# A change to a kernel

A Trainium2 kernel in raw Bass. Each change is traced through the code before it is run; then its result is given, and at the end why.

## The inputs

From the reference program:

~~~python
D_MODEL = 1024
BATCH = 1
SEQ = 512
DEPTH = 2
HEAD_DIM = 64
N_HEADS = D_MODEL // HEAD_DIM
N_KV = 4
HPG = N_HEADS // N_KV
Q_WIDTH = N_HEADS * HEAD_DIM
KV_WIDTH = N_KV * HEAD_DIM
CMP_LEN = 32
CMP_STRIDE = 16
CMP_HIDDEN = 256
SLC_LEN = 64
N_SELECT = 16
NSA_WINDOW = 512
NSA_QBLK = 64
NSA_IN = Q_WIDTH + 6 * KV_WIDTH + 3 * N_HEADS
NSA_SPLITS = (Q_WIDTH, Q_WIDTH + KV_WIDTH, Q_WIDTH + 2 * KV_WIDTH, Q_WIDTH + 3 * KV_WIDTH,
              Q_WIDTH + 4 * KV_WIDTH, Q_WIDTH + 5 * KV_WIDTH, Q_WIDTH + 6 * KV_WIDTH)
SWA_WINDOW = 128
SWA_QBLK = 128
N_BUCKETS = 32
MAX_DISTANCE = 128
N_EXPERTS = 16
N_GROUPS = 4
EXPERTS_PER_GROUP = N_EXPERTS // N_GROUPS
TOP_K = 2
D_EXPERT = 256
N_A_LAYERS = max(1, DEPTH // 2)
N_B_LAYERS = DEPTH - N_A_LAYERS
ALPHA = (2.0 * DEPTH) ** 0.25
BETA = (8.0 * DEPTH) ** -0.25
LN_EPS = 1e-5
NEG = -1e30
ATTN_SCALE = HEAD_DIM ** -0.5
kernel_name = 'nsa_swa_sink_yoco_grouped_moe'
_drawn_inputs = setup_inputs
def setup_inputs(seed: int = 0) -> dict:
    key = jax.random.key(seed)
    ks = jax.random.split(key, 24)
    D = D_MODEL
    nrm = lambda k, shape, s: jax.random.normal(k, shape, jnp.float32) * s
    return {
        'x': nrm(ks[0], (BATCH, SEQ, D), 1.0),
        'c': nrm(ks[1], (BATCH, D), 1.0),
        'nsa_w_in': nrm(ks[2], (N_A_LAYERS, D, NSA_IN), D ** -0.5),
        'cmp_k_w1': nrm(ks[3], (N_A_LAYERS, CMP_LEN * HEAD_DIM, CMP_HIDDEN), (CMP_LEN * HEAD_DIM) ** -0.5),
        'cmp_k_w2': nrm(ks[4], (N_A_LAYERS, CMP_HIDDEN, HEAD_DIM), CMP_HIDDEN ** -0.5),
        'cmp_v_w1': nrm(ks[5], (N_A_LAYERS, CMP_LEN * HEAD_DIM, CMP_HIDDEN), (CMP_LEN * HEAD_DIM) ** -0.5),
        'cmp_v_w2': nrm(ks[6], (N_A_LAYERS, CMP_HIDDEN, HEAD_DIM), CMP_HIDDEN ** -0.5),
        'cmp_k_pos': nrm(ks[7], (N_A_LAYERS, CMP_LEN, HEAD_DIM), 0.1),
        'cmp_v_pos': nrm(ks[8], (N_A_LAYERS, CMP_LEN, HEAD_DIM), 0.1),
        'nsa_w_out': nrm(ks[9], (N_A_LAYERS, Q_WIDTH, D), Q_WIDTH ** -0.5 * BETA),
        'swa_w_q': nrm(ks[10], (N_B_LAYERS, D, Q_WIDTH), D ** -0.5),
        'swa_sinks': nrm(ks[11], (N_B_LAYERS, N_HEADS), 0.5),
        'swa_w_out': nrm(ks[12], (N_B_LAYERS, Q_WIDTH, D), Q_WIDTH ** -0.5 * BETA),
        'shared_w_kv': nrm(ks[13], (D, 2 * KV_WIDTH), D ** -0.5),
        'rel_bias': nrm(ks[14], (N_BUCKETS, N_HEADS), 0.5),
        'router_w': nrm(ks[15], (D, N_EXPERTS), D ** -0.5),
        'router_b': nrm(ks[16], (N_EXPERTS,), 0.01),
        'moe_w_gate': nrm(ks[17], (DEPTH, N_EXPERTS, D, D_EXPERT), D ** -0.5),
        'moe_w_up': nrm(ks[18], (DEPTH, N_EXPERTS, D, D_EXPERT), D ** -0.5),
        'moe_w_down': nrm(ks[19], (DEPTH, N_EXPERTS, D_EXPERT, D), D_EXPERT ** -0.5 * BETA),
        'ada_w': nrm(ks[20], (DEPTH, D, 6 * D), 0.1 * D ** -0.5),
        'ada_b': nrm(ks[21], (DEPTH, 6 * D), 0.02),
        'ln_g': 1.0 + nrm(ks[22], (DEPTH, 2, D), 0.02),
        'ln_b': nrm(ks[23], (DEPTH, 2, D), 0.02),
    }
def setup_inputs(seed=0):
    import zlib
    import numpy as np
    out = dict(_drawn_inputs(seed))
    spreads = {}
    factors = {'cmp_k_pos': 14.961, 'swa_sinks': 8.0}
    for name, (base, spread) in spreads.items():
        noise = np.random.default_rng([zlib.crc32(name.encode()), seed]).standard_normal(out[name].shape)
        drawn = base * np.exp(spread * noise) if base else spread * noise
        out[name] = __import__('jax').numpy.asarray(drawn.astype(out[name].dtype))
    for name, factor in factors.items():
        out[name] = (out[name] * factor).astype(out[name].dtype)
    return out
~~~

## The kernel

This version passes the check below. Parts that the changes do not touch are left out, as marked.

~~~python
from contextlib import ExitStack
import concourse.bass as bass
import numpy as np
from concourse import mybir
F32 = mybir.dt.float32
ALU = mybir.AluOpType
ACT = mybir.ActivationFunctionType
AX = mybir.AxisListType
P = 128
D = 1024
T = 512
KD = D // P
NT = T // P
NH, NG, HD = 16, 4, 64
HPG = NH // NG
# ... lines 16 to 21 left out
N_EXP, D_EXP = 16, 256
EPG = 4
NE_GRP = N_EXP // EPG
# ... lines 25 to 32 left out
RING = 3
# ... lines 34 to 64 left out
def build(nc, t):
    with ExitStack() as ctx:
# ... lines 67 to 73 left out
        O = sb("O", [P, NT, D])
# ... lines 75 to 77 left out
        WORK = sb("WORK", [P, 6144])
# ... lines 79 to 127 left out
        silu = WORK[:, 0:512].rearrange("p (b n) -> p b n", b=2)
        hmid = WORK[:, 512:1024].rearrange("p (b n) -> p b n", b=2)
# ... lines 130 to 145 left out
        for layer in range(2):
# ... lines 147 to 169 left out
        evac = {"A": sem("evac_act"), "D": sem("evac_dve")}
# ... lines 171 to 183 left out
        items = {}
# ... lines 185 to 191 left out
        item("wq0", 2, NG)
# ... lines 193 to 195 left out
        SLOTS = RING + 1
        ROUNDS = N_EXP // SLOTS
        before_experts = {0: list(loaded)}
        for n in range(SLOTS):
            loaded[n] += 48 * ROUNDS
        item("wkv", 0)
        item("wq1", 1, NG)
# ... lines 203 to 206 left out
        def slot(name):
            s = items[name][0]
            return ring[:, s, :]
        def wait_item(eng, name):
            s, before = items[name]
# ... lines 212 to 218 left out
        names = ("qproj qt bias_even bias_odd score logit expo turn pte_act pte_dve pv cscore cshift cexp cprob cturn "
                 "cpt cpv comb heads").split()
# ... lines 221 to 226 stand in the diff
        ln_norm = [sem(f"ln_norm{n}") for n in range(4)]
        ln_gain = [sem(f"ln_gain{n}") for n in range(4)]
# ... lines 229 to 235 left out
        U = [2 * NT, NT]
# ... lines 237 to 241 left out
        def _(sp):
            def load(name, dst, src, after=None):
                if after is not None:
                    for s, v in after:
                        sp.wait_ge(s, v)
                sp.dma_start(dst, src).then_inc(landed[items[name][0]], 16)
# ... lines 248 to 257 left out
            def used(names):
                out = []
                for n in names:
                    if isinstance(n, tuple):
                        out.append(n)
# ... lines 263 to 268 stand in the diff
            n = 0
            for layer in range(2):
# ... lines 271 to 279 left out
            for n, name in enumerate(first_items):
                after_ = release[first_items[n - RING]] if n >= RING else None
                if name.startswith("ada"):
                    ada_item(0, int(name[5]), int(name[7]), after_)
                elif name in ("kcvc", "ksvs", "kwvw"):
                    b = {"kcvc": 0, "ksvs": 1, "kwvw": 2}[name]
                    matrix(name, win[:, c0 + 2 * b * KVW:c0 + 2 * (b + 1) * KVW], after_)
                else:
                    matrix(name, t["cmp_k_w1" if name == "w1k" else "cmp_v_w1"][0], after_)
                if name == "ada0.0.2":
                    sp.dma_start(X[:, :, :], t["x"].rearrange("o (i p) n -> p (o i) n", p=P)).then_inc(x_in, 16)
                if name in ("kcvc", "kwvw"):
                    c = 1 if name == "kcvc" else 2
                    sp.wait_ge(product, stage[f"ada0.{c - 1}"][-1] + 1)
                    sp.dma_start(adab, t["ada_b"][0:1, c * PART:(c + 1) * PART]).then_inc(adab_in, 16)
            def attention_loads(layer):
                S = A[layer]
                wq = win[:, 0:QW] if layer == 0 else t["swa_w_q"][0]
                name = f"wq{layer}"
                dst = slot(name)[:, 0:KD * KVW].rearrange("p (k n) -> p k n", k=KD)
# ... lines 300 to 313 stand in the diff
            for s, v in release[[n for n in first_items if items[n][0] == 2][-1]]:
                sp.wait_ge(s, v)
            sp.wait_ge(toeplitz, 32)
            sp.wait_ge(product, stage["cmp"][-1] + 1)
            for e in "AD":
                sp.wait_ge(evac[e], max(nth[j] for j in range(stage["cmp"][-1] + 1) if jobs[j] == e))
            attention_loads(0)
            for n, name in enumerate(next_items):
                s = items[name][0]
# ... lines 323 to 335 stand in the diff
                    ada_item(1, c, q, after_)
                else:
                    b = int(name[-1])
                    matrix(name, t["nsa_w_out"][0][:, b * 512:(b + 1) * 512], after_)
            def norm_params(n):
                layer, sub = n // 2, n % 2
                sp.dma_start(lng, t["ln_g"][layer, sub:sub + 1, :].to_broadcast([P, D])).then_inc(ln_in, 16)
                sp.dma_start(lnb, t["ln_b"][layer, sub:sub + 1, :].to_broadcast([P, D])).then_inc(ln_in, 16)
            def expert_load(layer, s, e):
                dst = ring[:, s, :] if s < RING else KTV[:, :]
                for j, w in enumerate(("moe_w_gate", "moe_w_up")):
                    sp.dma_start(dst[:, j * 2048:(j + 1) * 2048].rearrange("p (k n) -> p k n", k=KD),
                                 t[w][layer][bass.ds(e, 1)].rearrange("o (k p) n -> p (o k) n", p=P))\
                        .then_inc(landed[s], 16)
                sp.dma_start(dst[:, 4096:6144].rearrange("p (k n) -> p k n", k=2),
                             t["moe_w_down"][layer][bass.ds(e, 1)].rearrange("o (k p) n -> p (o k) n", p=P))\
                    .then_inc(landed[s], 16)
            def expert_loads(layer):
                for s in range(SLOTS):
# ... lines 355 to 379 stand in the diff
                sp.dma_start(t["out"][0, i * P:(i + 1) * P, :], X[:, i, :]).then_inc(stored, 16)
            sp.wait_ge(stored, 16 * NT)
        @block.gpsimd
        def _(pool):
# ... lines 384 to 402 left out
            pool.dma_start(routb[:, :], t["router_b"].rearrange("(o n) -> o n", o=1).to_broadcast([P, N_EXP])).then_inc(small_in, 16)
            pool.dma_start(nsink[:, :], t["swa_sinks"].to_broadcast([P, NH])).then_inc(small_in, 16)
            wait_evacuated(pool, "bias")
# ... lines 406 to 408 left out
            for src, dst, n, row in ((scratch_back, bias_back, T, 640), (scratch_near, bias_near, 2 * WINDOW, 384)):
                shifted = bass.AP(tensor=src.tensor, offset=P - 1, ap=[[row, NH], [-1, P], [1, n]])
                pool.dma_start(dst, shifted).then_inc(toeplitz, 16)
            def heads(layer):
# ... lines 413 to 419 stand in the diff
                            nc.gpsimd.tensor_tensor(o, v[:, :, 0, :], v[:, :, 1, :], ALU.add).then_inc(S["heads"], 1)
                        else:
                            nc.gpsimd.tensor_copy(o, osc[:, 0:NT, :]).then_inc(S["heads"], 1)
# ... lines 423 to 431 left out
            heads(0)
            norm(0)
            norm(1)
            heads(1)
# ... lines 436 to 438 left out
        def _(pe):
# ... lines 440 to 459 left out
            def turn(name, rows):
# ... lines 461 to 486 left out
            for j, (o, n) in zip(stage["bias"], ((BACK, 512), (BACK + 512, 128), (NEAR, 384))):
                mm(bank(j)[0:NH, 0:n], relb[:, :], OH[:, o:o + n], True, True).then_inc(product, 1)
# ... lines 489 to 529 left out
            for name, src in (("w1k", KC2), ("w1v", VC2)):
                for m in range(2):
                    j = next(js)
                    wait_bank(pe, j)
                    for k in range(CK):
                        last = mm(bank(j)[:, 0:NG * NC], as_matrix(name, 256, CK)[:, k, m * P:(m + 1) * P],
# ... lines 536 to 540 left out
            for m in range(2):
                last = mm(bank(j)[0:HD, 0:NG * NC], w2[:, 0, m, :], hid[:, 0, m, 0:NG * NC], m == 0, m == 1)
            last.then_inc(product, 1)
            wait_bank(pe, jv)
            for g in range(NG):
# ... lines 546 to 549 left out
            def attention(layer):
                S = A[layer]
                n_units = HPG * U[layer]
                w = slot(f"wq{layer}")[:, 0:KD * KVW].rearrange("p (k n) -> p k n", k=KD)
                s, before = items[f"wq{layer}"]
                with pe.Fori(0, NG) as g:
# ... lines 556 to 571 stand in the diff
                        last.then_inc(S["turn"], 1)
# ... lines 573 to 581 stand in the diff
                                      V[:, b, k0 // P + k, bass.ds(g * HD, HD)], k == 0, k == ext // P - 1)
# ... lines 583 to 600 stand in the diff
                                              KC[:, bass.ds(g, 1), :].rearrange("p o n -> p (o n)"), True, True)
                                last.then_inc(S["cscore"], 1)
                            scores(u)
# ... lines 604 to 618 stand in the diff
                                          VC[0:NC, bass.ds(g * HD, HD)], True, True)
# ... lines 620 to 629 stand in the diff
                for i in range(NT):
# ... lines 631 to 639 left out
            def route(layer):
                pe.wait_ge(ln_done[2 * layer], NT)
                turn(f"hf{layer}", X)
# ... lines 643 to 645 left out
                for i in range(NT):
                    for k in range(KD):
                        last = mm(bank(j)[:, i * N_EXP:(i + 1) * N_EXP], HT[:, k, i * P:(i + 1) * P], routw[:, k, :],
                                  k == 0, k == KD - 1)
                last.then_inc(product, 1)
            def experts(layer):
                S = M[layer]
                R = SLOTS
                n_units = R * NT
                wait_evacuated(pe, f"rout{layer}")
                with pe.Fori(0, ROUNDS) as r:
# ... lines 657 to 659 left out
                    for u in range(n_units + 2):
                        if u < n_units:
                            s, i = divmod(u, NT)
# ... lines 663 to 691 stand in the diff
                                    last = mm(ps[4 + 2 * (v % 2) + b][:, :], hmidT[:, v % 2, k, :],
                                              w[:, k, b * 512:(b + 1) * 512], k == 0, k == 1)
                            last.then_inc(S["down"], 1)
            def wait_all(last):
                for e in "AD":
# ... lines 697 to 710 stand in the diff
            by_columns(stage["kv"][0:2], as_matrix("wkv"), (0, P), XTk)
# ... lines 712 to 719 left out
        def _(act):
# ... lines 721 to 723 left out
            def copy(out, j, src, scale=1.0):
                arrived(j)
                nc.scalar.activation(out, src, ACT.Copy, scale=scale).then_inc(evac["A"], 1)
            def mine(name):
                return [(n, j) for n, j in enumerate(stage[name]) if jobs[j] == "A"]
            (_, j), = mine("cond")
            arrived(j)
            nc.scalar.activation(cond[:, :], bank(j)[:, 0:KD], ACT.Silu).then_inc(evac["A"], 1)
            for i, j in mine("biasc"):
                copy(BC[:, i, :, :].rearrange("p n h -> p (n h)"), j, bank(j)[:, 0:NC * NH], -1.0)
            for b, j in mine("pos"):
                copy(posT[:, b, :], j, bank(j)[:, 0:CK])
            def modulated(name, layer, sub):
                for k, j in mine(name):
                    arrived(j)
                    nc.scalar.activation(HT[:, k, :], bank(j)[:, :], ACT.Identity,
                                         bias=adaC[:, layer, 2 * sub, k:k + 1],
                                         scale=adaC[:, layer, 2 * sub + 1, k:k + 1]).then_inc(evac["A"], 1)
            def ada_rows(layer, c):
                for n, j in mine(f"ada{layer}.{c}"):
                    arrived(j)
                    q = n - 1
                    nc.scalar.activation(G[:, layer, c - 1, q * 512:(q + 1) * 512], bank(j)[:, :], ACT.Identity,
                                         bias=ones[:, 0:1]).then_inc(evac["A"], 1)
            wait_evacuated(act, "ada0.0")
            modulated("hT0", 0, 0)
            for n, j in mine("kcvc"):
                arrived(j)
                split_halves(lambda o, i: nc.scalar.activation(o, i, ACT.Copy), KC2 if n < 2 else VC2, n % 2, bank(j)).then_inc(evac["A"], 1)
            act.wait_ge(consts, 3)
            ada_rows(0, 1)
            def keys_values(name, b):
                for n, j in mine(name):
# ... lines 757 to 762 left out
                    last.then_inc(evac["A"], 1)
# ... lines 764 to 767 left out
            nc.scalar.activation(GT[:, :, :].rearrange("p i n -> p (i n)"), bank(j)[:, 0:NT * 3 * NH],
                                 ACT.Sigmoid).then_inc(evac["A"], 1)
            ada_rows(0, 2)
            wait_evacuated(act, "posb")
            for n, j in mine("hid"):
                arrived(j)
                nc.scalar.activation(hid[:, n // 2, n % 2, 0:NG * NC], bank(j)[:, 0:NG * NC], ACT.Gelu_apprx_tanh,
                                     bias=posb[:, n // 2, n % 2:n % 2 + 1]).then_inc(evac["A"], 1)
            def attention(layer):
                S = A[layer]
# ... lines 778 to 784 stand in the diff
                        last.then_inc(S["qt"], 1)
                    for u in range(n_units + LAG - 1):
                        hh, n = divmod(u, U[layer])
# ... lines 788 to 812 stand in the diff
                for i in range(NT):
# ... lines 814 to 816 left out
                    nc.scalar.activation(lnx[:, i % 2, :], X[:, i, :], ACT.Identity, scale=mv[:, i, 2:3],
                                         bias=mv[:, i, 3:4]).then_inc(ln_norm[n], 1)
# ... lines 819 to 822 left out
            def route(layer):
# ... lines 824 to 827 left out
                nc.scalar.activation(rt[:, 0, :, :].rearrange("p i e -> p (i e)"), bank(j)[:, 0:NT * N_EXP],
                                     ACT.Sigmoid).then_inc(evac["A"], 1)
# ... lines 830 to 832 left out
            def experts(layer):
                S = M[layer]
                n_units = SLOTS * NT
# ... lines 836 to 854 stand in the diff
            for c in (1, 2):
# ... lines 856 to 869 left out
        def _(dve):
# ... lines 871 to 907 left out
            for (n, j), (o, w) in zip(mine("bias"), ((0, 512), (512, 128), (640, 384))):
                arrived(j)
                nc.vector.tensor_scalar(biasrow[:, o:o + w], bank(j)[0:NH, 0:w], -1.0, None, ALU.mult).then_inc(evac["D"], 1)
# ... lines 911 to 952 left out
            nc.vector.tensor_copy(KC[:, :, :].rearrange("p g n -> p (g n)"), bank(j)[0:HD, 0:NG * NC]).then_inc(evac["D"], 1)
            arrived(jv)
            nc.vector.tensor_copy(VC[0:NC, :], bank(jv)[0:NC, 0:KVW]).then_inc(evac["D"], 1)
            def attention(layer):
                S = A[layer]
                n_units = HPG * U[layer]
                nu = U[layer]
                per = HPG * (10 if layer == 0 else 3)
                with dve.Fori(0, NG) as g:
# ... lines 962 to 971 stand in the diff
                            nc.vector.tensor_tensor(osc[:, 0:nu, :],
                                                    ps[3][:, 0:nu * HD].rearrange("p (u d) -> p u d", d=HD),
                                                    small[:, 32:32 + nu].unsqueeze(2).to_broadcast([P, nu, HD]),
                                                    ALU.mult).then_inc(S["comb"], 1)
                            return
                        gates = GT[:, :, :].rearrange("p i (b h) -> p i b h", b=3)
                        rs = small[:, 0:nu].rearrange("p (i b) -> p i b", b=2)
                        link(nc.vector.reciprocal(small[:, 0:nu], sums[:, hh % 2, :]))
                        link(nc.vector.tensor_tensor(rs, rs, gates[:, :, 1:3, bass.ds(h, 1)].rearrange("p i b o -> p i (b o)"),
# ... lines 981 to 987 stand in the diff
                    for u in range(n_units + LAG + 1):
                        hh, n = divmod(u, nu)
                        if u >= nu + LAG - 0 and (u - LAG) % nu == 0:
                            combine((u - LAG) // nu - 1)
# ... lines 992 to 999 stand in the diff
                                link(nc.vector.tensor_reduce(small[:, 40:44], Pc[:, :, 0:NC], AX.X, ALU.min))
                                nc.vector.tensor_tensor(Pc[:, :, 0:NC], Pc[:, :, 0:NC],
# ... lines 1002 to 1008 stand in the diff
                                link(nc.vector.reciprocal(small[:, 52:56], small[:, 48:52]))
                                gates = GT[:, :, :].rearrange("p i (b h) -> p i b h", b=3)
                                link(nc.vector.tensor_tensor(small[:, 56:60], small[:, 52:56],
                                                             gates[:, :, 0, bass.ds(g * HPG + hh, 1)].rearrange("p i o -> p (i o)"),
                                                             ALU.mult))
                                nc.vector.tensor_tensor(Pc[:, :, 0:NC], Pc[:, :, 0:NC],
                                                        small[:, 56:60].unsqueeze(2).to_broadcast([P, NT, NC]),
# ... lines 1016 to 1025 stand in the diff
                            nc.vector.tensor_tensor_reduce(logits[:, u % 2, 0:ext], ps[4 + u % 2][:, 0:ext],
# ... lines 1027 to 1041 stand in the diff
            def residual(n, i, b, branch, src_psum):
                x = X[:, i, b * 512:(b + 1) * 512]
# ... lines 1044 to 1077 left out
            def route(layer):
# ... lines 1079 to 1082 left out
                score = rt[:, 5, :, 0:NE_GRP]
# ... lines 1084 to 1090 left out
                link(tt(sbias, s, routb[:, :].unsqueeze(1).to_broadcast([P, NT, N_EXP]), ALU.add))
                link(nc.vector.memset(rank, 0.0))
                first = True
                for a in range(EPG):
                    for b in range(a + 1, EPG):
                        if first:
                            link(tt(score, member(sbias, a), member(sbias, b), ALU.add))
                            first = False
                        else:
                            link(tt(pair, member(sbias, a), member(sbias, b), ALU.add))
                            link(tt(score, score, pair, ALU.max))
# ... lines 1102 to 1105 left out
                link(nc.vector.tensor_reduce(best.rearrange("p i o -> p (i o)"), score, AX.X, ALU.max))
                link(nc.vector.memset(free, 1.0))
                for a in range(NE_GRP):
                    link(tt(hit[:, :, a:a + 1], score[:, :, a:a + 1], best, ALU.is_ge))
# ... lines 1110 to 1117 left out
                tt(moeg[:, :, :], tmp, free.to_broadcast([P, NT, N_EXP]), ALU.mult).then_inc(routed[layer], 1)
                link(nc.vector.memset(O[:, :, :], 0.0))
                dve.wait_ge(routed[layer], 1)
            def experts(layer):
                S = M[layer]
                R = SLOTS
                n_units = R * NT
# ... lines 1125 to 1148 stand in the diff
                        residual(n, i, b, O[:, i, b * 512:(b + 1) * 512], 0)
                    norm_stats(n, i)
# ... lines 1151 to 1157 stand in the diff
            output(0)
            route(0)
            experts(0)
            for k, (n, j) in enumerate([(n, j) for n, j in enumerate(stage["xT1"])]):
                dve.wait_ge(evac["A"], nth[j])
# ... lines 1163 to 1191 left out
~~~

## The check

Each version is built for the chip and then run in the instruction-level simulator with its race detector on. The run must end, and the outputs must be finite and agree with the reference within bounds. A version can fail by a data race, a semaphore race, a deadlock, NaN or inf, wrong values, a read of memory that it has not written, or a refusal by the build. The simulator fills memory that was never written with NaN and refuses most reads of bytes that still belong to an earlier tile.

## Change 1, to the kernel above

~~~diff
--- before.py
+++ after.py
@@ -221,6 +221,7 @@
         A = [{n: sem(f"{n}{layer}") for n in names} for layer in range(2)]
         mnames = "gu silu hmid hturn hmt down accum".split()
         M = [{n: sem(f"m_{n}{layer}") for n in mnames} for layer in range(2)]
+        PRIMED = 1
         ln_var = [sem(f"ln_var{n}") for n in range(4)]
         ln_rstd = [sem(f"ln_rstd{n}") for n in range(4)]
         ln_nb = [sem(f"ln_nb{n}") for n in range(4)]
@@ -263,6 +264,10 @@
                     else:
                         out.append((product, stage[n][-1] + 1))
                 return out
+            for sems in A + M:
+                for n, primed in sems.items():
+                    if not n.startswith("bias"):
+                        sp.sem_inc(primed, PRIMED)
             sp.dma_start(c8, t["c"].rearrange("o (k p) -> (o k) p", p=P)).then_inc(c_in, 16)
             sp.dma_start(adab, t["ada_b"][0:1, 0:PART]).then_inc(adab_in, 16)
             done_ada = {}
@@ -300,14 +305,14 @@
                 width = units[layer][-1][3]
                 table = bias_back if layer == 0 else bias_near
                 with sp.Fori(0, NG) as g:
-                    sp.wait_ge(S["qproj"], g * 2)
+                    sp.wait_ge(S["qproj"], PRIMED + g * 2)
                     sp.dma_start(dst, wq[:, bass.ds(g * KVW, KVW)].rearrange("(k p) n -> p k n", p=P))\
                         .then_inc(landed[items[name][0]], 16)
                     for hh in range(HPG):
                         if hh >= 2:
-                            sp.wait_ge(S["logit"], g * (HPG * U[layer]) + (hh - 1) * U[layer])
+                            sp.wait_ge(S["logit"], PRIMED + g * (HPG * U[layer]) + (hh - 1) * U[layer])
                         else:
-                            sp.wait_ge(S["logit"], g * (HPG * U[layer]))
+                            sp.wait_ge(S["logit"], PRIMED + g * (HPG * U[layer]))
                         sp.dma_start(B[:, hh % 2, 0:width],
                                      table[bass.ds(g * HPG + hh, 1)].rearrange("o p n -> p (o n)"))\
                             .then_inc(S["bias_odd" if hh % 2 else "bias_even"], 16)
@@ -323,13 +328,13 @@
                 if n >= RING:
                     after_ = release[next_items[n - RING]]
                 elif s == 2:
-                    after_ = [(A[0]["qproj"], 2 * NG)]
+                    after_ = [(A[0]["qproj"], PRIMED + 2 * NG)]
                 else:
                     after_ = release[[m for m in first_items if items[m][0] == s][-1]]
                 if name.startswith("ada"):
                     c, q = int(name[5]), int(name[7])
                     if q == 0:
-                        sp.wait_ge(A[0]["heads"], NH)
+                        sp.wait_ge(A[0]["heads"], PRIMED + NH)
                         if c:
                             sp.wait_ge(product, stage[f"ada1.{c - 1}"][-1] + 1)
                         sp.dma_start(adab, t["ada_b"][1:2, c * PART:(c + 1) * PART]).then_inc(adab_in, 16)
@@ -355,25 +360,25 @@
                     expert_load(layer, s, s)
                 with sp.Fori(1, ROUNDS) as r:
                     for s in range(SLOTS):
-                        sp.wait_ge(M[layer]["down"], r * (NT * SLOTS) + NT * (s + 1 - SLOTS))
+                        sp.wait_ge(M[layer]["down"], PRIMED + r * (NT * SLOTS) + NT * (s + 1 - SLOTS))
                         expert_load(layer, s, r * SLOTS + s)
             sp.wait_ge(product, stage["ada1.2"][-1] + 1)
             norm_params(0)
             sp.wait_ge(product, stage["wo0"][-1] + 1)
             expert_loads(0)
-            sp.wait_ge(M[0]["accum"], NT * N_EXP)
+            sp.wait_ge(M[0]["accum"], PRIMED + NT * N_EXP)
             norm_params(1)
-            sp.wait_ge(M[0]["down"], NT * N_EXP)
+            sp.wait_ge(M[0]["down"], PRIMED + NT * N_EXP)
             matrix("wkv", t["shared_w_kv"], None)
             attention_loads(1)
             matrix("wo1.0", t["swa_w_out"][0][:, 0:512], None)
             matrix("wo1.1", t["swa_w_out"][0][:, 512:1024], [(product, stage["kv"][-1] + 1)])
-            sp.wait_ge(A[1]["heads"], NH)
-            sp.wait_ge(A[1]["pv"], NH * U[1])
+            sp.wait_ge(A[1]["heads"], PRIMED + NH)
+            sp.wait_ge(A[1]["pv"], PRIMED + NH * U[1])
             norm_params(2)
             sp.wait_ge(product, stage["wo1"][-1] + 1)
             expert_loads(1)
-            sp.wait_ge(M[1]["accum"], NT * N_EXP)
+            sp.wait_ge(M[1]["accum"], PRIMED + NT * N_EXP)
             norm_params(3)
             for i in range(NT):
                 sp.wait_ge(ln_done[3], i + 1)
@@ -413,7 +418,7 @@
                 S = A[layer]
                 with pool.Fori(0, NG) as g:
                     for hh in range(HPG):
-                        pool.wait_ge(S["comb"], g * HPG + hh + 1)
+                        pool.wait_ge(S["comb"], PRIMED + g * HPG + hh + 1)
                         o = O[:, :, bass.ds((g * HPG + hh) * HD, HD)]
                         if layer == 0:
                             v = osc.rearrange("p (i b) d -> p i b d", b=2)
@@ -556,16 +561,16 @@
                     def scores(u):
                         i, b, k0, ext = units[layer][u % U[layer]]
                         if u >= 2:
-                            pe.wait_ge(S["logit"], g * n_units + u - 1)
+                            pe.wait_ge(S["logit"], PRIMED + g * n_units + u - 1)
                         apart(pe)
                         mm(ps[4 + u % 2][:, 0:ext], QT[:, u // U[layer], i * P:(i + 1) * P],
                            KT[:, b, bass.ds(g, 1), k0:k0 + ext].rearrange("p o t -> p (o t)"), True, True)\
                             .then_inc(S["score"], 1)
                     def turns(u):
                         ext = units[layer][u % U[layer]][3]
-                        pe.wait_ge(S["expo"], g * n_units + u + 1)
+                        pe.wait_ge(S["expo"], PRIMED + g * n_units + u + 1)
                         if u >= 2:
-                            pe.wait_ge(S["pte_act" if u % 2 == 0 else "pte_dve"], g * (n_units // 2) + u // 2)
+                            pe.wait_ge(S["pte_act" if u % 2 == 0 else "pte_dve"], PRIMED + g * (n_units // 2) + u // 2)
                         for k in range(ext // P):
                             last = nc.tensor.transpose(ps[6 + u % 2][:, k * P:(k + 1) * P],
                                                        probs[:, u % 2, k * P:(k + 1) * P], ident[:, :])
@@ -573,9 +578,9 @@
                     def values(u):
                         i, b, k0, ext = units[layer][u % U[layer]]
                         hh, n = divmod(u, U[layer])
-                        pe.wait_ge(S["pte_act" if u % 2 == 0 else "pte_dve"], g * (n_units // 2) + u // 2 + 1)
+                        pe.wait_ge(S["pte_act" if u % 2 == 0 else "pte_dve"], PRIMED + g * (n_units // 2) + u // 2 + 1)
                         if n == 0:
-                            pe.wait_ge(S["comb"], g * HPG + hh)
+                            pe.wait_ge(S["comb"], PRIMED + g * HPG + hh)
                         apart(pe)
                         for k in range(ext // P):
                             last = mm(ps[3][:, n * HD:(n + 1) * HD], probsT[:, u % 2, k * P:(k + 1) * P],
@@ -583,18 +588,18 @@
                         last.then_inc(S["pv"], 1)
                     pe.wait_ge(landed[s], g * 16 + (before + 16))
                     if layer == 0:
-                        pe.wait_ge(S["cpt"], g * HPG)
+                        pe.wait_ge(S["cpt"], PRIMED + g * HPG)
                     for m in range(2):
                         for k in range(KD):
                             last = mm(ps[1 + m][:, :], w[:, k, m * P:(m + 1) * P], HT[:, k, :], k == 0, k == KD - 1)
                         last.then_inc(S["qproj"], 1)
-                    pe.wait_ge(S["qt"], g * 2 + 2)
+                    pe.wait_ge(S["qt"], PRIMED + g * 2 + 2)
                     for u in range(n_units + LAG):
                         hh, n = divmod(u, U[layer])
                         if u < n_units:
                             if layer == 0 and n == 0:
                                 if hh:
-                                    pe.wait_ge(S["cshift"], g * HPG + hh)
+                                    pe.wait_ge(S["cshift"], PRIMED + g * HPG + hh)
                                 apart(pe)
                                 for i in range(NT):
                                     last = mm(ps[1][:, i * NCP:i * NCP + NC], QT[:, hh, i * P:(i + 1) * P],
@@ -604,15 +609,15 @@
                         if 0 <= u - LAG + 1 < n_units:
                             turns(u - LAG + 1)
                         if layer == 0 and n == 5 and u < n_units:
-                            pe.wait_ge(S["cprob"], g * HPG + hh + 1)
+                            pe.wait_ge(S["cprob"], PRIMED + g * HPG + hh + 1)
                             if hh:
-                                pe.wait_ge(S["cpt"], g * HPG + hh)
+                                pe.wait_ge(S["cpt"], PRIMED + g * HPG + hh)
                             for i in range(NT):
                                 last = nc.tensor.transpose(ps[2][0:NC, i * P:(i + 1) * P], Pc[:, i, 0:NC], ident[:, :])
                             last.then_inc(S["cturn"], 1)
                         if layer == 0 and n == 7 and u < n_units:
-                            pe.wait_ge(S["cpt"], g * HPG + hh + 1)
-                            pe.wait_ge(S["comb"], g * HPG + hh)
+                            pe.wait_ge(S["cpt"], PRIMED + g * HPG + hh + 1)
+                            pe.wait_ge(S["comb"], PRIMED + g * HPG + hh)
                             apart(pe)
                             for i in range(NT):
                                 last = mm(ps[0][:, i * HD:(i + 1) * HD], PcT[0:NC, i * P:(i + 1) * P],
@@ -620,10 +625,10 @@
                             last.then_inc(S["cpv"], 1)
                         if u >= LAG:
                             values(u - LAG)
-                    pe.wait_ge(S["comb"], g * HPG + HPG)
+                    pe.wait_ge(S["comb"], PRIMED + g * HPG + HPG)
             def output(layer):
                 turn_name = f"oT{layer}"
-                pe.wait_ge(A[layer]["heads"], NH)
+                pe.wait_ge(A[layer]["heads"], PRIMED + NH)
                 turn(turn_name, O)
                 wait_evacuated(pe, turn_name)
                 js = iter(stage[f"wo{layer}"])
@@ -663,29 +668,29 @@
                             if i == 0:
                                 pe.wait_ge(landed[s], r * 48 + (before_experts[layer][s] + 48))
                             if u >= 2:
-                                pe.wait_ge(S["hmid"], r * n_units + u - 1)
+                                pe.wait_ge(S["hmid"], PRIMED + r * n_units + u - 1)
                             else:
-                                pe.wait_ge(S["hmid"], r * n_units)
+                                pe.wait_ge(S["hmid"], PRIMED + r * n_units)
                             w = weights(u)[:, 0:4096].rearrange("p (b k n) -> p k b n", b=2, k=KD)
                             for k in range(KD):
                                 last = mm(ps[u % 2][:, :], HT[:, k, i * P:(i + 1) * P], w[:, k, :, :], k == 0, k == KD - 1)
                             last.then_inc(S["gu"], 1)
                         if 1 <= u <= n_units:
                             v = u - 1
-                            pe.wait_ge(S["hmid"], r * n_units + v + 1)
+                            pe.wait_ge(S["hmid"], PRIMED + r * n_units + v + 1)
                             if v >= 2:
-                                pe.wait_ge(S["hmt"], r * n_units + v - 1)
+                                pe.wait_ge(S["hmt"], PRIMED + r * n_units + v - 1)
                             for m in range(2):
                                 last = nc.tensor.transpose(ps[2 + v % 2][:, m * P:(m + 1) * P],
                                                            hmid[:, v % 2, m * P:(m + 1) * P], ident[:, :])
                             last.then_inc(S["hturn"], 1)
                         if u >= 2:
                             v = u - 2
-                            pe.wait_ge(S["hmt"], r * n_units + v + 1)
+                            pe.wait_ge(S["hmt"], PRIMED + r * n_units + v + 1)
                             if v >= 2:
-                                pe.wait_ge(S["accum"], r * n_units + v - 1)
+                                pe.wait_ge(S["accum"], PRIMED + r * n_units + v - 1)
                             else:
-                                pe.wait_ge(S["accum"], r * n_units)
+                                pe.wait_ge(S["accum"], PRIMED + r * n_units)
                             w = weights(v)[:, 4096:6144].rearrange("p (k n) -> p k n", k=2)
                             for b in range(2):
                                 for k in range(2):
@@ -697,14 +702,14 @@
                     pe.wait_ge(evac[e], max(nth[j] for j in range(stage[last][-1] + 1) if jobs[j] == e))
             wait_all("cmp")
             attention(0)
-            pe.wait_ge(A[0]["heads"], NH)
+            pe.wait_ge(A[0]["heads"], PRIMED + NH)
             for c in range(3):
                 ada(1, c)
             output(0)
             route(0)
             experts(0)
             pe.wait_ge(ln_done[1], NT)
-            pe.wait_ge(M[0]["accum"], NT * N_EXP)
+            pe.wait_ge(M[0]["accum"], PRIMED + NT * N_EXP)
             turn("xT1", X)
             wait_evacuated(pe, "xT1")
             wait_item(pe, "wkv")
@@ -778,7 +783,7 @@
                 n_units = HPG * U[layer]
                 with act.Fori(0, NG) as g:
                     for m in range(2):
-                        act.wait_ge(S["qproj"], g * 2 + m + 1)
+                        act.wait_ge(S["qproj"], PRIMED + g * 2 + m + 1)
                         for half in range(2):
                             last = nc.scalar.activation(QT[:, 2 * m + half, :], ps[1 + m][half * HD:(half + 1) * HD, :],
                                                         ACT.Copy, scale=-SCALE)
@@ -788,25 +793,25 @@
                         if u < n_units:
                             i, b, k0, ext = units[layer][n]
                             if layer == 0 and n == 1:
-                                act.wait_ge(S["cshift"], g * HPG + hh + 1)
+                                act.wait_ge(S["cshift"], PRIMED + g * HPG + hh + 1)
                                 nc.scalar.activation(Pc[:, :, 0:NC], Pc[:, :, 0:NC], ACT.Exp, scale=-1.0).then_inc(S["cexp"], 1)
-                            act.wait_ge(S["logit"], g * n_units + u + 1)
+                            act.wait_ge(S["logit"], PRIMED + g * n_units + u + 1)
                             if u >= 2:
-                                act.wait_ge(S["turn"], g * n_units + u - 1)
+                                act.wait_ge(S["turn"], PRIMED + g * n_units + u - 1)
                             nc.scalar.activation(probs[:, u % 2, 0:ext], logits[:, u % 2, 0:ext], ACT.Exp, scale=-1.0,
                                                  bias=mins[:, hh % 2, n:n + 1],
                                                  accum_out=sums[:, hh % 2, n:n + 1]).then_inc(S["expo"], 1)
                             if layer == 1 and n == NT - 1:
-                                act.wait_ge(S["cprob"], g * HPG + hh + 1)
+                                act.wait_ge(S["cprob"], PRIMED + g * HPG + hh + 1)
                                 nc.scalar.activation(sink_exp[:, hh % 2, :], sink_diff[:, hh % 2, :], ACT.Exp).then_inc(S["cexp"], 1)
                             if layer == 0 and n == 6:
-                                act.wait_ge(S["cturn"], g * HPG + hh + 1)
+                                act.wait_ge(S["cturn"], PRIMED + g * HPG + hh + 1)
                                 nc.scalar.activation(PcT[0:NC, :], ps[2][0:NC, :], ACT.Copy).then_inc(S["cpt"], 1)
                         v = u - LAG + 1
                         if v >= 0 and v % 2 == 0:
-                            act.wait_ge(S["turn"], g * n_units + v + 1)
+                            act.wait_ge(S["turn"], PRIMED + g * n_units + v + 1)
                             if v >= 2:
-                                act.wait_ge(S["pv"], g * n_units + v - 1)
+                                act.wait_ge(S["pv"], PRIMED + g * n_units + v - 1)
                             ext = units[layer][v % U[layer]][3]
                             nc.scalar.activation(probsT[:, 0, 0:ext], ps[6][:, 0:ext], ACT.Copy).then_inc(S["pte_act"], 1)
             def norm(n):
@@ -836,19 +841,19 @@
                 with act.Fori(0, ROUNDS) as r:
                     for u in range(n_units + 1):
                         if u < n_units:
-                            act.wait_ge(S["gu"], r * n_units + u + 1)
+                            act.wait_ge(S["gu"], PRIMED + r * n_units + u + 1)
                             if u >= 2:
-                                act.wait_ge(S["hmid"], r * n_units + u - 1)
+                                act.wait_ge(S["hmid"], PRIMED + r * n_units + u - 1)
                             else:
-                                act.wait_ge(S["hmid"], r * n_units)
+                                act.wait_ge(S["hmid"], PRIMED + r * n_units)
                             nc.scalar.activation(silu[:, u % 2, :], ps[u % 2][:, 0:D_EXP], ACT.Silu).then_inc(S["silu"], 1)
                         if u >= 1:
                             v = u - 1
-                            act.wait_ge(S["hturn"], r * n_units + v + 1)
+                            act.wait_ge(S["hturn"], PRIMED + r * n_units + v + 1)
                             if v >= 2:
-                                act.wait_ge(S["down"], r * n_units + v - 1)
+                                act.wait_ge(S["down"], PRIMED + r * n_units + v - 1)
                             else:
-                                act.wait_ge(S["down"], r * n_units)
+                                act.wait_ge(S["down"], PRIMED + r * n_units)
                             nc.scalar.activation(hmidT[:, v % 2, :, :].rearrange("p m n -> p (m n)"),
                                                  ps[2 + v % 2][:, 0:2 * P], ACT.Copy).then_inc(S["hmt"], 1)
             attention(0)
@@ -962,10 +967,10 @@
                     steps.enter(g, per)
                     def combine(hh):
                         h = g * HPG + hh
-                        dve.wait_ge(S["pv"], g * n_units + (hh + 1) * nu)
-                        dve.wait_ge(S["heads"], g * HPG + hh)
+                        dve.wait_ge(S["pv"], PRIMED + g * n_units + (hh + 1) * nu)
+                        dve.wait_ge(S["heads"], PRIMED + g * HPG + hh)
                         if layer == 1:
-                            dve.wait_ge(S["cexp"], g * HPG + hh + 1)
+                            dve.wait_ge(S["cexp"], PRIMED + g * HPG + hh + 1)
                             link(nc.vector.tensor_tensor(small[:, 16:16 + nu], sums[:, hh % 2, 0:nu], sink_exp[:, hh % 2, :],
                                                          ALU.add))
                             link(nc.vector.reciprocal(small[:, 32:32 + nu], small[:, 16:16 + nu]))
@@ -981,7 +986,7 @@
                                                      ALU.mult))
                         link(nc.vector.tensor_tensor(osc[:, :, :], ps[3][:, :].rearrange("p (u d) -> p u d", d=HD),
                                                      small[:, 0:nu].unsqueeze(2).to_broadcast([P, nu, HD]), ALU.mult))
-                        dve.wait_ge(S["cpv"], g * HPG + hh + 1)
+                        dve.wait_ge(S["cpv"], PRIMED + g * HPG + hh + 1)
                         v = osc.rearrange("p (i b) d -> p i b d", b=2)[:, :, 0, :]
                         nc.vector.tensor_tensor(v, v, ps[0][:, 0:NT * HD].rearrange("p (i d) -> p i d", d=HD),
                                                 ALU.add).then_inc(S["comb"], 1)
@@ -992,8 +997,8 @@
                         if u < n_units:
                             i, b, k0, ext = units[layer][n]
                             if layer == 0 and n == 1:
-                                dve.wait_ge(S["cscore"], g * HPG + hh + 1)
-                                dve.wait_ge(S["cturn"], g * HPG + hh)
+                                dve.wait_ge(S["cscore"], PRIMED + g * HPG + hh + 1)
+                                dve.wait_ge(S["cturn"], PRIMED + g * HPG + hh)
                                 link(nc.vector.tensor_tensor(
                                     Pc[:, :, 0:NC], ps[1][:, 0:NT * NCP].rearrange("p (i n) -> p i n", i=NT)[:, :, 0:NC],
                                     BC[:, :, :, bass.ds(g * HPG + hh, 1)].rearrange("p i n o -> p i (n o)"), ALU.add))
@@ -1002,7 +1007,7 @@
                                                         small[:, 40:44].unsqueeze(2).to_broadcast([P, NT, NC]),
                                                         ALU.subtract).then_inc(S["cshift"], 1)
                             if layer == 0 and n == 3:
-                                dve.wait_ge(S["cexp"], g * HPG + hh + 1)
+                                dve.wait_ge(S["cexp"], PRIMED + g * HPG + hh + 1)
                                 link(nc.vector.tensor_tensor(Pc[:, :, 0:NC], Pc[:, :, 0:NC], maskc[:, :, :], ALU.mult))
                                 link(nc.vector.tensor_reduce(small[:, 44:48], Pc[:, :, 0:NC], AX.X, ALU.add))
                                 link(nc.vector.tensor_scalar(small[:, 48:52], small[:, 44:48], 1e-30, None, ALU.max))
@@ -1016,10 +1021,10 @@
                                                         ALU.mult).then_inc(S["cprob"], 1)
                             if layer == 1 and n == 0:
                                 link(nc.vector.tensor_copy(sink_now[:, hh % 2:hh % 2 + 1], nsink[:, bass.ds(g * HPG + hh, 1)]))
-                            dve.wait_ge(S["score"], g * n_units + u + 1)
+                            dve.wait_ge(S["score"], PRIMED + g * n_units + u + 1)
                             dve.wait_ge(S["bias_odd" if hh % 2 else "bias_even"], g * (8 * HPG) + 16 * (hh // 2 + 1))
                             if u >= 2:
-                                dve.wait_ge(S["expo"], g * n_units + u - 1)
+                                dve.wait_ge(S["expo"], PRIMED + g * n_units + u - 1)
                             apart(dve)
                             full = units[layer][-1][3]
                             start = sink_now[:, hh % 2:hh % 2 + 1] if layer == 1 else 3.0e38
@@ -1027,15 +1032,15 @@
                                                            B[:, hh % 2, full - ext:full], 1.0, start, ALU.add, ALU.min,
                                                            mins[:, hh % 2, n:n + 1]).then_inc(S["logit"], 1)
                             if layer == 1 and n == NT - 1:
-                                dve.wait_ge(S["logit"], g * n_units + u + 1)
+                                dve.wait_ge(S["logit"], PRIMED + g * n_units + u + 1)
                                 nc.vector.tensor_scalar(sink_diff[:, hh % 2, :], mins[:, hh % 2, 0:NT],
                                                         sink_now[:, hh % 2:hh % 2 + 1], None,
                                                         ALU.subtract).then_inc(S["cprob"], 1)
                         v = u - LAG + 1
                         if 0 <= v < n_units and v % 2 == 1:
-                            dve.wait_ge(S["turn"], g * n_units + v + 1)
+                            dve.wait_ge(S["turn"], PRIMED + g * n_units + v + 1)
                             if v >= 2:
-                                dve.wait_ge(S["pv"], g * n_units + v - 1)
+                                dve.wait_ge(S["pv"], PRIMED + g * n_units + v - 1)
                             ext = units[layer][v % nu][3]
                             nc.vector.tensor_copy(probsT[:, 1, 0:ext], ps[7][:, 0:ext]).then_inc(S["pte_dve"], 1)
                 steps.leave(NG)
@@ -1125,24 +1130,24 @@
                 with dve.Fori(0, ROUNDS) as r:
                     for u in range(n_units + 2):
                         if u < n_units:
-                            dve.wait_ge(S["silu"], r * n_units + u + 1)
+                            dve.wait_ge(S["silu"], PRIMED + r * n_units + u + 1)
                             if u >= 2:
-                                dve.wait_ge(S["hturn"], r * n_units + u - 1)
+                                dve.wait_ge(S["hturn"], PRIMED + r * n_units + u - 1)
                             else:
-                                dve.wait_ge(S["hturn"], r * n_units)
+                                dve.wait_ge(S["hturn"], PRIMED + r * n_units)
                             nc.vector.tensor_tensor(hmid[:, u % 2, :], silu[:, u % 2, :], ps[u % 2][:, D_EXP:2 * D_EXP],
                                                     ALU.mult).then_inc(S["hmid"], 1)
                         if u >= 2:
                             v = u - 2
                             e, i = divmod(v, NT)
-                            dve.wait_ge(S["down"], r * n_units + v + 1)
-                            dve.wait_ge(S["accum"], r * n_units + max(v - NT + 1, 0))
+                            dve.wait_ge(S["down"], PRIMED + r * n_units + v + 1)
+                            dve.wait_ge(S["accum"], PRIMED + r * n_units + max(v - NT + 1, 0))
                             for b in range(2):
                                 y = O[:, i, b * 512:(b + 1) * 512]
                                 last = nc.vector.scalar_tensor_tensor(
                                     y, ps[4 + 2 * (v % 2) + b][:, :], moeg[:, i, bass.ds(r * R + e, 1)], y, ALU.mult, ALU.add)
                             last.then_inc(S["accum"], 1)
-                dve.wait_ge(S["accum"], NT * N_EXP)
+                dve.wait_ge(S["accum"], PRIMED + NT * N_EXP)
                 n = 2 * layer + 1
                 for i in range(NT):
                     for b in range(2):
@@ -1151,7 +1156,7 @@
                 norm_apply(n)
             dve.wait_ge(consts, 4)
             attention(0)
-            dve.wait_ge(A[0]["heads"], NH)
+            dve.wait_ge(A[0]["heads"], PRIMED + NH)
             for c in range(3):
                 ada_sums(1, c)
                 ada_columns(1, c)
~~~

### Trace

1. Hunks in order.
- 221: adds `PRIMED = 1`, a Python constant. No buffer.
- 263: on SP, before the first DMA, loops over `A + M` and calls `sp.sem_inc(primed, PRIMED)` for every name not starting with "bias".
- 300, 323, 355: SP waits on `qproj`, `logit`, `heads`, `down`, `accum`, `pv`, each raised by 1.
- 413: Pool wait on `comb` raised by 1.
- 556 to 620: PE attention waits on `logit`, `expo`, `pte_act`, `pte_dve`, `comb`, `cpt`, `qt`, `cshift`, `cprob` raised by 1. The waits on `landed` stay.
- 663 to 697: PE waits on `heads`, `hmid`, `hmt`, `accum`.
- 778 to 836: ACT waits on `qproj`, `cshift`, `logit`, `turn`, `cprob`, `cturn`, `pv`, `gu`, `hmid`, `hturn`, `down`.
- 962 to 1151: DVE waits on `pv`, `heads`, `cexp`, `cpv`, `cscore`, `cturn`, `score`, `expo`, `logit`, `turn`, `silu`, `hturn`, `down`, `accum`. The `bias_odd`/`bias_even` wait stays.
No tile, shape, bank or address changes.

2. Which semaphores start at 1? `A` is built per layer from 20 names, among them `bias_even` and `bias_odd`. The filter leaves 18 per layer, 36 in all. `M` has 7 per layer, none starting with "bias", so 14. SP issues 50 increments of 1. `ln_var`, `landed`, `evac`, `product`, `routed`, `ln_done` and `steps` are not in these dictionaries and keep their bases. The two bias semaphores take `.then_inc(..., 16)` from DMA and are waited at `g * (8 * HPG) + 16 * (hh // 2 + 1)`: with g=0, hh=0 that is 16, with g=3, hh=3 it is 96+32=128. Per g each parity receives two DMAs, 32, and 8*HPG=32. Base 0 is right, and the filter matches the unraised wait. The Trainium skill's DMA page asks that a DMA semaphore be 0 at first use and waited at multiples of 16, which the exclusion preserves.

3. Is any wait on a primed semaphore left at its old threshold? Such a wait would pass one increment early. By name, from the printed waits:
- `qproj`: SP load, the SP tuple `PRIMED + 2 * NG`, ACT; all raised.
- `qt`: PE `PRIMED + g * 2 + 2`.
- `score`: DVE. `logit`: SP two branches, PE, ACT, DVE twice.
- `expo`: PE, DVE. `turn`: ACT twice, DVE twice.
- `pte_act`/`pte_dve`: both PE waits. `pv`: SP, ACT, DVE twice.
- `cscore`, `cpv`: DVE. `cshift`: PE, ACT. `cexp`: DVE in both layers. `cprob`: PE, ACT. `cturn`: ACT, DVE. `cpt`: PE four places.
- `comb`: Pool, PE three. `heads`: SP two, PE two, DVE two.
- `gu`: ACT. `silu`: DVE. `hmid`: PE three, ACT two. `hturn`: ACT, DVE two. `hmt`: PE two. `down`: SP two, ACT two, DVE. `accum`: SP two, PE three, DVE two.
No printed wait is missed. Left-out lines, such as 1163 to 1191, are said to be untouched; a wait on one of these names there would be one short, but none is shown.

4. Is any wait raised that has no primed increment behind it? That could hang. The tuple for slot 2 is `(A[0]["qproj"], PRIMED + 2 * NG)` = 9. PE makes 2 per g over 4 trips, 8, plus 1 is 9: met. Last trips: `heads` 1+16 with 16 Pool increments; `accum` 1+4*16=65 with 64 DVE increments; `pv` layer 1 is 1+16*4=65 with 64 PE increments. All finals are reachable.

5. First, middle and last trips of the expert loop, n_units = 16. r=0, u=0: PE waits `hmid` ≥ 1, met by SP alone. u=2: `hmid` ≥ 1+0+1=2, one DVE product plus SP's. r=2, u=5: ≥ 1+32+4=37, 36 products. r=3, last v=15: `hmt` ≥ 1+48+16=65, 64 ACT copies. SP reload at r=1, s=0: `down` ≥ 1+16+4*(1-4)=5, four units of slot 0. At r=3, s=3: 1+48+0=49. Each count minus 1 equals the old one.

6. Can a wait now be met by a different set of increments? `hmid` ≥ 2 could be reached by SP's 1 plus one DVE increment, or by two DVE increments if SP's came late. Thus the order of SP's increments against each engine's first increment matters. All 50 precede `sp.dma_start(c8, ...)` in SP's program. The Trainium skill's PSUM page says semaphore operations run on the sequencer itself; its DMA page says waits and dispatch are done by the issuing sequencer before the DMA is handed on. No engine datapath is involved on SP, so no completion gap as behind a matmul arises.

7. Does every engine's first increment follow an SP DMA issued after that loop? PE's first `qproj` follows `pe.wait_ge(landed[s], g * 16 + (before + 16))`, fed by the `wq0` load, which SP issues long after. ACT's first `qt` follows `qproj`; PE's `score` follows `qt`; DVE's `logit` follows `score`; ACT's `expo` follows `logit`; PE's `turn` follows `expo`; `pte_*` follow `turn`; `pv` follows `pte_*`; DVE's `comb` follows `pv`; Pool's `heads` follows `comb`. For the compressed branch, `cscore` comes after the `qt` wait, then `cshift`, `cexp`, `cprob`, `cturn`, `cpt`, `cpv` in a chain. In layer 1 `cprob` follows `logit` and `cexp` follows `cprob`.

8. The same for `M`: PE's `gu` follows `landed[s]` for an expert load by SP; `silu` follows `gu`, `hmid` follows `silu`, `hturn` follows `hmid`, `hmt` follows `hturn`, `down` follows `hmt`, `accum` follows `down`. Thus SP's +1 is always the first increment, and value 1+n always means exactly n increments of the producer. The suspicion of two incrementing engines closes on the `landed` waits.

9. What of waits at the bare base, formerly ≥ 0? In g=0, `values(0)` waits `comb` ≥ 1, `combine(0)` waits `heads` ≥ 1, `act` waits `down` ≥ 1. Each is met by SP's already ordered increment, with no dependence on the waiter. SP's own `qproj` ≥ 1 follows its own program order. No cycle arises. In g=3, `cpt` ≥ 1+12 as the loop opens needs the 12 copies of earlier groups.

10. Builder form. `PRIMED + g * 2` puts the integer on the left of a loop value, where the old code put it on the right; whether the builder takes that, and `sp.sem_inc`, is not printed. No semaphore is added, so the semaphore limit is not approached by this change. No operand or memory access is added.

11. Weighing: the riskiest addition is a second incrementing engine on 45 of the 50 semaphores. It is closed by SP's program order before the first `dma_start` and by the `landed` waits before every producer's first increment. All printed waits move together and bias stays at zero. The remainder of the risk lies in left-out waits and in the builder form. The forecast is a pass.

Verdict before the run: it passes the check (chance of passing: 82 in 100).

### Result

The version passed the check.

## Why change 1 passed

A near version failed with a data race:

~~~text
RaceCondition: Single-core race (core 0)
READ(O) without proper synchronization with prior op WRITE(O) which is Pool instruction #78, but this READ is only synchronized with Pool instructions through #77.
Prior Instruction I-616 :  PL TensorCopy out=[dt.float32@O_set:R[Pool_tmp_621][[4096, 128], [1024, 4], [1, 64]]] in=[dt.float32@XT_set+3072:[[4096, 128], [1, 256]]]  update:S[heads1]++1
[cut]
~~~

From that version to this one:

~~~diff
--- before.py
+++ after.py
@@ -629,5 +629,5 @@
             def output(layer):
                 turn_name = f"oT{layer}"
-                pe.wait_ge(A[layer]["heads"], NH)
+                pe.wait_ge(A[layer]["heads"], PRIMED + NH)
                 turn(turn_name, O)
                 wait_evacuated(pe, turn_name)
~~~

The fragile point is a wait left at its old value after SP adds 1 to the semaphore at the start. The line that keeps `O` safe in layer 1 is `pe.wait_ge(A[layer]["heads"], PRIMED + NH)` in `output`: 1 + 16 = 17, reached only when all 16 head copies by Pool have counted. The value read as 1 plus the copies done holds because SP's increment stands before its first DMA.

The near version kept `NH` there. 16 is met by SP's 1 plus 15 copies, so `turn(turn_name, O)` may read `O` while the last head's columns are being written. The message says just this: the READ of `O` is synchronized through Pool #77, the unsynchronized write is #78, a copy to `O` that updates `heads1`. It does not print the reader; the transpose in `turn` is the likely one.

It names layer 1, where the printed PE code has no other `heads` wait before `output(1)`. In layer 0 PE passes `pe.wait_ge(A[0]["heads"], PRIMED + NH)` right after `attention(0)`, which covers the short wait there. The rule comes from the code's counting: a wait on a primed semaphore must grow by what was added.

On a chip. No chip run of this version is shown, and a pass in the simulator leaves that open.

The trace in hindsight. The forecast was right. Step 3 decided it, listing `heads` with two PE waits, both raised; steps 6 to 8 closed the order of SP's increments.

Step 3 miscounts three names. "`logit`: SP two branches, PE, ACT, DVE twice": DVE waits on it once, for `sink_diff`. "`turn`: ACT twice, DVE twice": DVE waits once, before the `probsT[:, 1, ...]` copy. "`cpt`: PE four places": three, at the loop's start, at n == 5 and at n == 7. All of these are raised, so the conclusion stands.

The pass settles step 10's doubt about `sp.sem_inc` and `PRIMED + g * 2`, for this build. Step 3's remark on left-out waits was an open doubt; the simulator reported no fault from them.

To carry over. When a change gives semaphores a non-zero start, list every wait on each of them and check that its threshold grew by the same amount, including waits outside the loops such as the one in `output`, and that the starting increment comes before every producer's first.
